# A change to a kernel

A Trainium2 kernel in raw Bass. Each change is traced through the code before it is run; then its result is given, and at the end why.

## The inputs

From the reference program:

~~~python
D_MODEL = 1024
BATCH = 1
SEQ = 512
DEPTH = 2
CHUNK = 64
MIX_WIDTH = D_MODEL
ATT_HEADS = 8
ATT_HEAD_DIM = 64
ATT_WIDTH = ATT_HEADS * ATT_HEAD_DIM
LEFT_CHUNKS = 8
BAND = (LEFT_CHUNKS + 1) * CHUNK
REL_CLIP = 256
RET_HEADS = 4
RET_HEAD_DIM = 128
RET_WIDTH = RET_HEADS * RET_HEAD_DIM
SPLIT_WIDTHS = (ATT_WIDTH, ATT_WIDTH, ATT_WIDTH, ATT_WIDTH,
                RET_WIDTH, RET_WIDTH, RET_WIDTH, RET_WIDTH)
IN_WIDTH = sum(SPLIT_WIDTHS)
EPS = 1e-6
ROPE_BASE = 10000.0
NEG_INF = -1e30
DEPTH_2 = 1
D_MIX = D_MODEL
N_MIXERS = 4
GROUP_W = D_MIX // N_MIXERS
HEAD_DIM = 64
N_HEADS_GROUP = GROUP_W // HEAD_DIM
QK_SCALE = HEAD_DIM ** -0.5
POOL_WINDOWS = (2, 4, 8, 16)
POOL_CH = GROUP_W // len(POOL_WINDOWS)
MAX_WINDOW = 16
RWKV_DECAY_LORA = 64
RWKV_A_LORA = 64
RWKV_GATE_LORA = 128
RWKV_COLS = 3 * GROUP_W + RWKV_DECAY_LORA + RWKV_A_LORA + RWKV_GATE_LORA
RWKV_GN_EPS = 64e-5
GLA_GATE_LORA = 16
GLA_GATE_TAU = 16.0
GLA_COLS = 4 * GROUP_W + GLA_GATE_LORA
def setup_inputs(seed=0):
    out = dict(first_inputs(seed))
    for name, value in second_inputs(seed + 1).items():
        if name != "x":
            out[name + "_2"] = value
    return out
def setup_inputs(seed=0):
    import zlib
    import numpy as np
    out = dict(_drawn_inputs(seed))
    spreads = {}
    factors = {'rel_bias': 6.771,
     'pool_b_2': 8.0,
     'rwkv_w2_2': 2.879,
     'rwkv_k_k_2': 15.825,
     'rwkv_ln_w_2': 2.683,
     'rwkv_ln_b_2': 29.314}
    for name, (base, spread) in spreads.items():
        noise = np.random.default_rng([zlib.crc32(name.encode()), seed]).standard_normal(out[name].shape)
        drawn = base * np.exp(spread * noise) if base else spread * noise
        out[name] = __import__('jax').numpy.asarray(drawn.astype(out[name].dtype))
    for name, factor in factors.items():
        out[name] = (out[name] * factor).astype(out[name].dtype)
    return out
~~~

## The kernel

This version passes the check below. Parts that the changes do not touch are left out, as marked.

~~~python
import itertools
import math
from contextlib import ExitStack
import concourse.bass as bass
import numpy as np
from concourse import mybir
F32 = mybir.dt.float32
F32R = mybir.dt.float32r
I32 = mybir.dt.int32
ALU = mybir.AluOpType
ACT = mybir.ActivationFunctionType
AX_X = mybir.AxisListType.X
P = 128
SEQ = 512
D = 1024
KT = D // P
TT = SEQ // P
CHUNK = 64
# ... lines 19 to 26 left out
G = 256
# ... lines 28 to 31 left out
LEVELS = (64, 32, 16, 8, 4, 2, 1)
ORDER = (32, 16, 8, 4, 2, 1, 64, 128, 256)
HALF_E = math.exp(-0.5)
# ... lines 35 to 43 left out
TIME_BEFORE = {1: 0, 2: 1, MIX_NORM: 2, 4: MIX_NORM, LAST_NORM: 4}
ATT_STEPS = [(j, q) for j in range(ATT_HEADS // 2) for q in range(TT)]
# ... lines 46 to 50 left out
OUT_STEPS = ((0, 1, 0), (0, 1, 1), (1, 1, 0), (0, 0, 0), (0, 0, 1), (1, 1, 1), (1, 0, 0), (1, 0, 1))
COLS = {}
for _name, _n in (("gain0", 8), ("gain1", 8), ("final_gain", 8), ("norm_ffn1", 8), ("norm_mix", 8),
                  ("norm_ffn2", 8), ("norm_final", 8), ("pool_b", 2), ("pool_scale", 2),
                  ("rwkv_mu", 8), ("rwkv_w0", 2), ("rwkv_a0", 2), ("rwkv_k_k", 2), ("rwkv_k_a", 2),
                  ("rwkv_r_k", 2), ("gla_b", 2), ("hgrn_norm", 2), ("gla_norm", 2), ("lb_logits", 2), ("inv_freq", 1)):
    COLS[_name] = (sum(n for _, n in COLS.values()), _n)
N_COLS = sum(n for _, n in COLS.values())
N_SHARED = 128
MIXER = {"same_head": (0, 128), "before": (128, 64), "upto": (192, 64), "pairs": (256, 7 * 128),
         "pairs_ts": (1152, 64), "restart": (1216, 512), "chunk_pairs": (1728, 6 * 64), "chunk_ident": (2112, 64)}
# ... lines 62 to 71 stand in the diff
        ("inverse by S", "Pm,Gv,W1")):
    SHARED_BY.update((_name, _sem) for _name in _names.split(","))
class Signals:
    def __init__(self, nc, ctx, known):
        self.nc, self.ctx, self.known = nc, ctx, known
        self.sems, self.count, self.at, self.bank = {}, {}, {}, {}
# ... lines 78 to 86 left out
    def of(self, name, *key):
        if self.known is None:
            return self.sem(name), 1
        name, value = self.known[(name, *key)]
        return self.sem(name), value
class Engine:
    def __init__(self, e, signals):
        self.e, self.signals, self.last, self.seen = e, signals, None, {}
    def up(self, name, *key, by=1):
        s, sem = self.signals, SHARED_BY.get(name, name)
        s.count[sem] = s.count.get(sem, 0) + by
        s.at[(name, *key)] = self.last = (sem, s.count[sem])
        return s.sem(sem), by
# ... lines 100 to 102 left out
    def before(self):
        return self.signals.sem(self.last[0]), self.last[1]
    def wait_ge(self, sem, value):
        if value > self.seen.get(sem.name, 0):
            self.seen[sem.name] = value
            self.e.wait_ge(sem, value)
# ... lines 109 to 133 left out
        self.nc, self.names, self.at, self.end = nc, names, -(-at // 32) * 32, end
    def room(self, name, *shape, dt=F32):
        self.names[name] = self.names.get(name, 0) + 1
        size = -(-int(np.prod(shape)) * 4 // 32) * 32
        assert self.at + size <= self.end, (name, self.at + size, self.end)
        h = self.nc.alloc_sbuf_tensor_at(f"sb_{name}_{self.names[name]}", [P, *shape], dt, offset=self.at)
        self.at += size
        return h[(slice(None),) * (1 + len(shape))]
X_SYNC = 3
class Memory:
# ... lines 144 to 154 left out
        self.ident = self.shared
# ... lines 156 to 171 left out
        self.banks = [ctx.enter_context(nc.psum_tensor(f"bank{i}", [P, 512], F32)) for i in range(BANKS)]
# ... lines 173 to 175 left out
        for norm, at in ((FFN_NORM[0], self.gates_at), (FFN_NORM[1], self.scores_at)):
# ... lines 177 to 209 left out
    def feed_forward(self, r):
        m = Stage()
        m.h_high, m.h_low = (r.room(part, FT, SEQ, dt=F32R) for part in ("h_high", "h_low"))
        m.gate, m.up = r.room("gate", 2, SEQ), r.room("up", 2, SEQ)
        return m
    def mixers(self, region, rotary_at, xg_at, phase_at, end):
# ... lines 216 to 222 stand in the diff
        m.y_pool = r.room("y_pool", 2, SEQ)
        m.ga = r.room("ga", SEQ)
        m.y_tok = {name: r.room(f"y_{name}", TT, G) for name in ("hgrn", "rwkv", "gla")}
        m.y_feat = {name: flat(m.y_tok[name]).rearrange("p (f t) -> p f t", f=2) for name in ("hgrn", "gla")}
        m.key_sq = flat(m.y_tok["rwkv"]).rearrange("p (f n) -> p f n", f=2)
        first_at = r.at
        m.operands = {}
        for name in ("hgrn", "gla"):
            kq, c2 = r.room(f"kq_{name}", 2, 2, SEQ), r.room(f"c_{name}", 2, SEQ)
            k2, q2 = kq[:, 0], kq[:, 1]
            m.operands[name] = (q2, k2, c2, r.room(f"v_{name}", TT, 512))
# ... lines 234 to 248 left out
        m.mixed = r.room("mixed", 8, SEQ)
        m.shifted = r.room("shifted", 2, SEQ)
        r = region(xg_at, phase_at)
        m.kkE, m.rE, m.bI, m.kI = (r.room(n, 2, SEQ) for n in ("kkE", "rE", "bI", "kI"))
        tok_at = r.at
# ... lines 254 to 259 stand in the diff
        self.scores_at = first_at
        r = region(first_at, kept_at)
        m.M_rk, m.M_rb = (r.room(n, 4, TT * P)[:, :, 0:TT * CHUNK] for n in ("M_rk", "M_rb"))
        m.W2T = r.room("W2T", TT, 2, P)
        y_at = r.at
        two = lambda room: (room[:, :, 0:TT * CHUNK], room[:, :, TT * CHUNK:2 * TT * CHUNK])
# ... lines 266 to 268 left out
        m.Gv = flat(m.y_tok["rwkv"]).rearrange("p (h n) -> p h n", h=4)
        r = region(far_at, kept_at)
        m.W1, m.offset = r.room("W1", TT, G), r.room("offset", TT, G)
        r = region(y_at, kept_at)
        m.y_high, m.y_low = (r.room(n, KT, SEQ, dt=F32R) for n in ("y_high", "y_low"))
        free_k = flat(m.kI)
        m.S, m.S1, *m.fades = (tiles(free_k[:, n * 256:(n + 1) * 256]) for n in range(4))
        m.U = flat(m.kkE).rearrange("p (a b) -> p a b", b=G)
    def columns(self, name):
        at, n = COLS[name]
        return self.cols[:, at:at + n]
    def col(self, name, i, rows=slice(0, P)):
        if name == GAINS[MID_NORM]:
            return self.mid_gain[:, i:i + 1]
        at = COLS[name][0] + i
        return self.cols[rows, at:at + 1]
    def table(self, name):
        at, n = MIXER[name]
        return self.mix.mixer[:, at:at + n]
    def pairs(self, m):
        n = LEVELS.index(m)
        return self.table("pairs")[:, n * P:(n + 1) * P]
    def chunk_pairs(self, m):
        n = LEVELS.index(m) - 1
        return self.table("chunk_pairs")[:, n * CHUNK:(n + 1) * CHUNK]
    def pair_mask(self, m, n_tiles):
        v = halves(self.pairs(m), m, True)
        return v.unsqueeze(1).to_broadcast([P, n_tiles, v.shape[1], m])
class Stage:
    pass
def flat(ap):
    return ap.rearrange("p a b -> p (a b)")
def tiles(ap):
    return ap.rearrange("p (a b) -> p a b", b=P)
def chunks(ap):
    return ap.rearrange("p (a b) -> p a b", b=CHUNK)
def rows_of(c):
    return slice(CHUNK * c, CHUNK * c + CHUNK)
def in_chunk(t):
    return slice(CHUNK * t, CHUNK * t + CHUNK)
def groups_of(ap, b):
    return ap.rearrange("p (a b) -> p a b", b=b)
def over_tiles(ap, n=TT):
    return ap.unsqueeze(1).to_broadcast([P, n, ap.shape[-1]])
def halves(ap, m, right, dims="p (n c) -> p n c"):
    v = ap.rearrange(dims, c=2 * m) if "t" not in dims else ap.rearrange(dims, t=TT, c=2 * m)
    at = slice(m, 2 * m) if right else slice(0, m)
    return v[:, :, at] if len(v.shape) == 3 else v[:, :, :, at]
def by_halves(whole, left, right, size):
    n = 2 * SEQ // (2 * size)
    both = bass.AP(left.tensor, left.offset, [list(left.ap[0]), [2 * size, n], [right.offset + size - left.offset, 2],
                                              [1, size]])
    return whole.rearrange("p (n s c) -> p n s c", s=2, c=size), both
def head_tile(h):
    return slice(64 * (h % 2), 64 * (h % 2) + 64), h // 2
def near_slot(h):
    return 2 * (h % 2) + h // 2
def blk(i):
    return slice(i * P, (i + 1) * P)
# ... lines 328 to 337 left out
def tensor_engine(e, s, mem, units):
    p, of, bank = Engine(e, s), s.of, s.bank
    banks, x = mem.banks, mem.x
    emptied, held, turn, used = [None] * BANKS, set(), [0], [0]
    def take(key, freed_by):
        i = turn[0] % BANKS
        while i in held:
            turn[0] += 1
            i = turn[0] % BANKS
        turn[0] += 1
        if emptied[i]:
            p.wait_ge(*of(*emptied[i]))
        bank[key], emptied[i] = i, freed_by
        return i
# ... lines 352 to 354 left out
        bank[key], emptied[i] = i, freed_by
        held.discard(i)
        return i
    def group(out, pairs, *signal):
        for n, (lhsT, rhs) in enumerate(pairs):
            made = e.matmul(out, lhsT, rhs, start=n == 0, stop=n == len(pairs) - 1)
        if signal:
            made.then_inc(*p.up(*signal))
# ... lines 363 to 391 left out
        two = [(key, take(key, freed_by), next_unit()) for key, freed_by in outs]
# ... lines 393 to 454 left out
    def last_norm():
        n = LAST_NORM
        i = take(("rms", n), None)
        sums = ((("squares pooled", n, KT - 2), mem.square_sum), (("square", n, KT - 1), mem.square[:, (KT - 1) % 2, :]))
        for k, (made, squares) in enumerate(sums):
# ... lines 460 to 473 left out
        for k, sums in enumerate((mem.square_sum, mem.weighed_sum)):
# ... lines 475 to 478 left out
    def mid_spread():
# ... lines 480 to 483 left out
        p.wait_ge(*of("mid scaled"))
# ... lines 485 to 490 left out
    def layer(n):
# ... lines 492 to 504 left out
        def ret_scores(pair, j):
# ... lines 506 to 508 left out
            p.wait_ge(*of("rotated", n, "rk", pair))
            for part in range(2):
                for k in range(2):
# ... lines 512 to 514 left out
                    if part:
                        made.then_inc(*p.up("ret scores", n, 2 * pair + k, j))
# ... lines 517 to 599 left out
        for step, (g, half, pair) in enumerate(OUT_STEPS):
# ... lines 601 to 607 left out
            for f in two:
                for key in range(4):
                    c = blk((f % 2) * 4 + key)
                    p.wait_ge(*(of("ret low", n, TT - 1) if half else of("att low", n, key)))
# ... lines 612 to 630 left out
        for what, f in order[first:AHEAD]:
# ... lines 632 to 635 left out
        for what, f in order[AHEAD + 1:]:
# ... lines 637 to 649 left out
    def mixers():
# ... lines 651 to 658 left out
        def gram(what, two, left, right):
            out = [take((what, h), {"AT": ("XT made", 2, h), "X": ("X made", 2, h)}.get(what, (what, h))) for h in two]
            operand = operand_of[what]
            p.wait_ge(*of(operand, two[0] // 2) if operand == "bI" else of(operand))
            for t in range(TT):
                for c in (0, 1):
                    for h, i in zip(two, out):
# ... lines 666 to 669 left out
                        if t == TT - 1 and c:
                            made.then_inc(*p.up(what + " product", h))
# ... lines 672 to 677 left out
        def linear_attention(name, fill, before_last=None):
            q2, k2, c2, v2 = m.operands[name]
            fill(0)
            p.wait_ge(*of("decay summed", name, 1))
# ... lines 682 to 689 left out
            def scores(n):
                size, x2 = ORDER[n], m.E2[n % 2]
                p.wait_ge(*of("factors", name, n))
                if size <= 64:
                    two = [take(("pairs", name, n, k), ("pairs taken", name, n, k)) for k in range(2)]
                    for g in range(2):
                        for t in range(TT):
                            for k, i in enumerate(two):
# ... lines 698 to 700 left out
                                if g and t == TT - 1:
                                    made.then_inc(*p.up("pairs", name, n, k))
                else:
                    for two in HEAD_PAIRS:
                        out = [take(("pairs", name, n, h), ("far", name, n, h)) for h in two]
                        for k in range(2):
                            for h, i in zip(two, out):
# ... lines 708 to 714 left out
                                if k:
                                    made.then_inc(*p.up("pairs", name, n, h))
# ... lines 717 to 787 left out
        linear_attention("hgrn", fill_hgrn)
# ... lines 789 to 794 left out
        def key_norms():
            i = take(("key norm",), ("key floored",))
            p.wait_ge(*of("key squares"))
            for t in range(TT):
                for f in range(2):
                    at = 4 * t + 2 * f
                    group(banks[i][:, at:at + 2], [(m.key_sq[:, f, blk(t)], mem.table("same_head")[:, 0:P:64])], "key norm")
        def turn_keys():
            for f in range(2):
                i = take(("key turned", f), ("key scaled", f))
# ... lines 805 to 815 stand in the diff
                p.wait_ge(*of("rwkv sigmoid"))
                for j in range(2):
                    group(banks[i][:, j * G:(j + 1) * G], [(m.mixed[:, 7, blk(2 * half + j)], m.lora[:, 1, :])],
                          "gate out", half)
        projections = rwkv_steps()
        def fill_gla(n):
# ... lines 822 to 824 left out
            elif n < 6:
                next(projections)
                if n == 4:
                    key_norms()
                if n in (2, 4):
                    next(projections)
                if n == 5:
# ... lines 832 to 837 stand in the diff
        inverse(m, gram, turn_values)
        p.mark("TensorE at", "recurrence")
        recurrence(m)
    def inverse(m, gram, turn_values):
        def per_chunk(key, freed_by, left, right, out):
# ... lines 843 to 847 left out
        def chunk_of(ap):
            return lambda t, c: ap[rows_of(c), in_chunk(t)]
        whole = lambda b, t, c: b[rows_of(c), in_chunk(t)]
        def turn_operands(t):
            p.wait_ge(*of("kI"))
            for name, pair in (("tokA", (m.kkE, m.kI)), ("tokB", (m.bI, m.mixed[:, 4:6, :]))):
                i = take((name, t), (name, t))
                transposes(i, [pair[n // 2][:, n % 2, blk(t)] for n in range(4)], name + " turned", t)
        def bonus_sums(half):
            i = take(("bonus", half), ("bonus", half))
            p.wait_ge(*of("bonus products"))
            for t in (0, 1):
                for f in range(2):
                    at = 4 * t + 2 * f
                    group(banks[i][:, at:at + 2],
                          [(m.sigma[:, f, blk(2 * half + t)], mem.table("same_head")[:, 0:P:64])], "bonus in", half)
        gram("AT", HEAD_PAIRS[1], m.bI, m.kkE)
        gram("X", HEAD_PAIRS[1], m.kkE, m.bI)
        def gv_product(h):
            v_cols = slice(G + h * 64, G + (h + 1) * 64)
            p.wait_ge(*of("A_ak", h))
            p.wait_ge(*of("tokB", 1))
# ... lines 870 to 923 left out
        for two in HEAD_PAIRS:
# ... lines 925 to 1036 left out
def vector_engine(e, s, mem, units):
    v, of, x = Engine(e, s), s.of, mem.x
    done, used = [0], [0]
    def bank(*key):
        return mem.banks[s.bank[key]]
    def tt(out, a, b, op, *signal):
        v.wait_ge(*v.before())
        e.tensor_tensor(out, a, b, op).then_inc(*v.up(*signal))
    def ts(out, a, s1, s2, op0, op1, *signal):
        v.wait_ge(*v.before())
        e.tensor_scalar(out, a, s1, s2, op0, op1).then_inc(*v.up(*signal))
    def stt(out, a, scalar, b, op0, op1, *signal):
        v.wait_ge(*v.before())
        e.scalar_tensor_tensor(out=out, in0=a, scalar=scalar, in1=b, op0=op0, op1=op1).then_inc(*v.up(*signal))
    def recip(out, in_, *signal):
        v.wait_ge(*v.before())
        e.reciprocal(out, in_).then_inc(*v.up(*signal))
    def reduce(out, in_, *signal):
        v.wait_ge(*v.before())
        e.tensor_reduce(out, in_, AX_X, ALU.add).then_inc(*v.up(*signal))
    def scan(out, data, *signal):
        v.wait_ge(*v.before())
        e.tensor_tensor_scan(out, mem.table("restart"), data, 0.0, ALU.mult, ALU.add).then_inc(*v.up(*signal))
    def memset(out, value, *signal):
        if v.last:
            v.wait_ge(*v.before())
# ... lines 1063 to 1077 left out
    def use(n=1):
# ... lines 1079 to 1143 left out
    def rotary_tables():
# ... lines 1145 to 1149 left out
        v.wait_ge(*v.before())
# ... lines 1151 to 1157 left out
    def layer(n):
# ... lines 1159 to 1244 left out
        def scores(j, q):
# ... lines 1246 to 1248 left out
            for k in range(2):
# ... lines 1250 to 1252 left out
                if 4 * j + q >= 2:
                    before = ATT_STEPS[4 * j + q - 2]
                    v.wait_ge(*of("turned probs", n, 2 * before[0] + k, before[1]))
                v.wait_ge(*v.before())
# ... lines 1257 to 1264 left out
        def values(j):
            v.wait_ge(*of("values", n, j, TT - 1))
            v.wait_ge(*of("inverse rows", n, j))
# ... lines 1268 to 1297 left out
        for step, (g, half, pair) in enumerate(OUT_STEPS):
# ... lines 1299 to 1309 left out
    def feed_forward(w):
# ... lines 1311 to 1324 left out
        for f in range(FT):
# ... lines 1326 to 1329 left out
            v.wait_ge(*of("gate", w, f))
# ... lines 1331 to 1341 left out
    def mixers():
# ... lines 1343 to 1352 left out
        def linear_attention(name, fill, mix, between):
# ... lines 1354 to 1378 left out
            def factors(n):
                exps, k_and_q = by_halves(flat(m.E2[n % 2]), flat(k2), flat(q2), ORDER[n])
# ... lines 1381 to 1389 left out
            def scores(n):
# ... lines 1391 to 1393 left out
                for k in range(2):
                    data = bank("pairs", name, n, k)[:, :].rearrange("p (t n c) -> p t n c", t=2 * TT, c=size)
                    near = flat(m.near[:, 2 * k:2 * k + 2, :]).rearrange("p (t n c) -> p t n c", t=2 * TT, c=2 * size)
                    v.wait_ge(*of("pairs", name, n, k))
                    v.wait_ge(*v.before())
                    e.copy_predicated(near[:, :, :, size:], mem.pair_mask(size, 2 * TT).bitcast(I32),
                                      data).then_inc(*v.up("pairs taken", name, n, k))
# ... lines 1401 to 1414 left out
            def finish():
                squares = groups_of(flat(k2 if name == "hgrn" else mem.square), G)
                v.wait_ge(*of("mixed landed", name, 1))
# ... lines 1418 to 1429 left out
                v.wait_ge(*of("gate bent", name))
# ... lines 1431 to 1463 left out
        def gla_steps():
# ... lines 1465 to 1469 left out
            for f in range(2):
                v.wait_ge(*of("gla gate", f))
                ts(c2[:, f, :], bank("gla gate", f)[:, :], mem.col("gla_b", f), 0.0, ALU.add, ALU.min, "gla low", f)
            for f in range(2):
# ... lines 1474 to 1480 left out
                if f:
                    v.wait_ge(*of("gla logs"))
                    tt(flat(c2), flat(c2), flat(v2[:, 0:2, :]), ALU.subtract, *STEP)
# ... lines 1484 to 1491 left out
        finish_hgrn = linear_attention("hgrn", fill_hgrn, lambda n: None, lambda n: None)
# ... lines 1493 to 1495 left out
        def rwkv_steps():
            for f in range(8):
# ... lines 1498 to 1505 left out
                v.wait_ge(*of("rwkv own", f))
                stt(m.mixed[:, f, 1:], shifted[:, 0:SEQ - 1], mem.col("rwkv_mu", f), m.mixed[:, f, 1:],
                    ALU.mult, ALU.add, "rwkv mixed", f)
                yield
        rr, rk, kk, eI = m.mixed[:, 0:2, :], m.mixed[:, 2:4, :], m.bI, m.rE
# ... lines 1511 to 1521 stand in the diff
                v.wait_ge(*of("key turned", f))
# ... lines 1523 to 1533 stand in the diff
            first_triangles(m, 1)
        projections = rwkv_steps()
        def fill_gla(n):
            if n < 6:
                if n < 2:
# ... lines 1539 to 1544 left out
                    next(projections)
                    if n == 4:
                        floor_norms()
                    next(projections)
            elif n == 8:
                operand_steps()
# ... lines 1551 to 1557 stand in the diff
        v.wait_ge(*of(what + " product", h))
        tt(chunks(out), chunks(bank(what, h)[:, 0:TT * CHUNK]), over_tiles(mask), ALU.mult, what, h)
    def first_triangles(m, h):
        masked("AT", m.AT[:, h, :], h, mem.table("before"))
        for name, what, ap, mask in (("XT", "AT", m.XT, mem.chunk_pairs(1)), ("X", "X", m.X, mem.table("pairs_ts"))):
            v.wait_ge(*of(what + " product", h))
            v.wait_ge(*of(name + " preset", h))
            e.copy_predicated(chunks(ap[:, h, :]), over_tiles(mask).bitcast(I32),
                              chunks(bank(what, h)[:, 0:TT * CHUNK])).then_inc(*v.up(name + " made", 2, h))
    def inverse(m, finish_gla):
        first_triangles(m, 2)
        first_triangles(m, 3)
        finishing = finish_gla()
        def operand_steps():
            rr, rk, eI = m.mixed[:, 0:2, :], m.mixed[:, 2:4, :], m.rE
# ... lines 1573 to 1576 left out
            tt(m.kI, rk, eI, ALU.mult, "kI")
            yield
            for f in range(2):
                stt(m.sigma[:, f, :], rr[:, f, :], mem.col("rwkv_r_k", f), rk[:, f, :], ALU.mult, ALU.mult,
                    "bonus products")
            yield
            tt(m.rE, rr, m.eB, ALU.mult, "rE")
# ... lines 1584 to 1592 left out
        operands = operand_steps()
        for size in (2, 4, 8, 16, 32):
            def update(what, ap, right, h):
                part = halves(ap, size, right)
                v.wait_ge(*of(what + " step", size, h))
# ... lines 1598 to 1627 left out
    def recurrence(m):
# ... lines 1629 to 1651 left out
        def finish_tile(t):
# ... lines 1653 to 1665 left out
            v.wait_ge(*of("gate ready"))
# ... lines 1667 to 1670 left out
            rounded_low(m.y_low[part], tiles(bank("turned y", "rwkv", t)[:, 0:G]), m.y_high[part], "rwkv", t)
# ... lines 1672 to 1723 left out
def scalar_engine(e, s, mem, units, t):
    a, of, x = Engine(e, s), s.of, mem.x
    done, used = [0], [0]
    def bank(*key):
        return mem.banks[s.bank[key]]
    def act(out, in_, *signal, func=ACT.Identity, scale=1.0, bias=0.0, accum=None):
        if a.last:
            a.wait_ge(*a.before())
        e.activation(out, in_, func, bias=bias, scale=scale, accum_out=accum).then_inc(*a.up(*signal))
# ... lines 1733 to 1747 left out
    def use(n=1):
# ... lines 1749 to 1763 left out
    def square(norm, f):
        before = TIME_BEFORE.get(norm)
        x_made(norm, f)
        if before is not None:
            if f == 0:
                a.wait_ge(*of("rms", before))
            elif f == 1:
                a.wait_ge(*of(squares_by(before), before, KT - 1))
            if f == 2 or before == MID_NORM:
                a.wait_ge(*of("rms spread", before))
# ... lines 1774 to 1790 left out
    def mid_root():
# ... lines 1792 to 1795 left out
        a.wait_ge(*of("mid scaled"))
# ... lines 1797 to 1820 left out
    def layer(n):
# ... lines 1822 to 1830 left out
        def product(name, pieces):
            for u in range(KT // 2):
                use()
                for piece in range(pieces):
                    if u == KT // 2 - 1 and piece == pieces - 1:
                        for i in range(TT):
                            if landed(name, i) == name + " landed by S":
                                a.wait_ge(*of(name, n))
                                a.wait_ge(*of("rms side", n))
                                act(m.tok[name][:, i, :], bank(name, n, i)[:, :], landed(name, i), n, i,
                                    scale=mem.inv_rms_t[:, i:i + 1],
# ... lines 1842 to 1864 left out
        def turn_output(i):
            part = (slice(None), slice(None), blk(i))
            a.wait_ge(*of("turned y", n, i))
# ... lines 1868 to 1884 left out
        def turn_probs(j, q):
            keys = (q + 1) * P
            for k in range(2):
                h = 2 * j + k
                a.wait_ge(*of("turned probs", n, h, q))
# ... lines 1890 to 1893 left out
        def spread_inverses(j):
            at = 144 + 8 * (j % 2)
            a.wait_ge(*of("sums inverted", n, j))
# ... lines 1897 to 1924 left out
        for j in range(4):
            a.wait_ge(*of("ag scaled", n, j))
# ... lines 1927 to 1932 left out
        for step, (g, half, pair) in enumerate(OUT_STEPS):
# ... lines 1934 to 1941 left out
    def feed_forward(w):
# ... lines 1943 to 1951 left out
        for f in range(FT):
            b = f % 2
            use(units_at(f))
            a.wait_ge(*of("gate scaled", w, f))
# ... lines 1956 to 1959 left out
    def mixers():
# ... lines 1961 to 1964 left out
        def linear_attention(name, fill):
            q2, k2, c2, v2 = m.operands[name]
            def factor(n):
# ... lines 1968 to 1970 left out
                scale = 1.0 if name == "hgrn" else 1.0 / 16
# ... lines 1972 to 1977 left out
            def scores(n):
# ... lines 1979 to 1982 left out
                for h in HEADS:
                    a.wait_ge(*of("pairs", name, n, h))
# ... lines 1985 to 2001 left out
            for f in range(2):
                a.wait_ge(*of("values", name, f))
                act(m.y_feat[name][:, f, :], bank("values", name, f)[:, :], "values landed", name, f,
                    scale=0.125 if name == "hgrn" else 1.0)
# ... lines 2006 to 2017 left out
                    act(chunks(out[:, h, :]), over_tiles(mem.table("chunk_ident")), name + " preset", h)
        def land_mixed(name):
            a.wait_ge(*of("mixed", name, 1))
# ... lines 2021 to 2023 left out
        def bend_gate(name):
            gate = m.operands[name][3][:, :, G:]
            a.wait_ge(*of(landed("v", TT - 1), name, TT - 1))
            act(gate, gate, "gate bent", name, func=ACT.Sigmoid if name == "hgrn" else ACT.Silu)
        def value_steps(name):
            for u in range(KT // 2):
                use()
                if u == KT // 2 - 1:
                    a.wait_ge(*of("v", name))
                    for i in range(TT):
                        act(m.operands[name][3][:, i, :], bank("v", name, i)[:, :], "v landed by S", name, i,
                            scale=mem.inv_rms_t[:, i:i + 1])
# ... lines 2036 to 2072 left out
        def fill_hgrn(n):
            if n == 0:
# ... lines 2075 to 2077 left out
                for f in range(2):
                    for r in (slice(0, 64), slice(64, 128)):
                        a.wait_ge(*of("pool out", f, r.start))
                        act(m.y_pool[r, f, :], bank("pool out", f, r.start)[r, :], "y pool", f, r.start,
                            scale=mem.col("pool_scale", f, r), bias=small[r, 168 + f:169 + f])
            else:
                next(values_h if n < 3 else others if n < 8 else values_g)
        finish_hgrn = linear_attention("hgrn", fill_hgrn)
        land_mixed("hgrn")
        def rwkv_steps():
            for f in range(8):
# ... lines 2089 to 2092 left out
                act(m.mixed[:, f, :], m.shifted[:, f % 2, :], "rwkv own", f, scale=small[:, 100 + f:101 + f])
                yield
        def square_keys():
            a.wait_ge(*of("rwkv mixed", 3))
            for f in range(2):
                act(m.key_sq[:, f, :], m.mixed[:, 2 + f, :], "key squares", func=ACT.Square, scale=mem.col("rwkv_k_k", f))
        def low_rank_tanh():
            a.wait_ge(*of("rwkv mixed", 6))
            act(m.mixed[0:64, 6, :], m.mixed[0:64, 6, :], "rwkv tanh", func=ACT.Tanh)
        def spread_norms():
            a.wait_ge(*of("key norm"))
            a.wait_ge(*of("key inverse"))
            act(heads(flat(m.key_sq)), small[:, 176:192].unsqueeze(2).to_broadcast([P, 16, 64]), "key spread")
# ... lines 2106 to 2115 stand in the diff
            for f in range(2):
# ... lines 2117 to 2125 stand in the diff
                act(m.g_tok[:, 2 * half:2 * half + 2, :], groups_of(bank("gate out", half)[:, :], G),
                    "g tok", half)
        projections = rwkv_steps()
        def fill_gla(n):
            if n < 2:
# ... lines 2131 to 2134 left out
            elif n < 6:
# ... lines 2136 to 2141 left out
                if n == 4:
                    bend_gate("gla")
                    act(small[:, 250:251], mem.ones[:, 0:1], *STEP, func=ACT.Exp)
                if n in (2, 4):
                    next(projections)
# ... lines 2147 to 2156 stand in the diff
    def inverse(m, finish_gla, land_mixed):
        def land_tokens(t):
            for name, out in (("tokA", m.tokA), ("tokB", m.tokB)):
                a.wait_ge(*of(name + " turned", t))
                act(out[:, t, :], bank(name, t)[:, :], name, t)
# ... lines 2162 to 2164 left out
        def land_bonus(half):
            a.wait_ge(*of("bonus in", half))
            act(mem.small[:, 112 + 8 * half:120 + 8 * half], bank("bonus", half)[:, 0:8], "bonus", half)
        for size in (2, 4, 8, 16, 32):
            def product(h):
                a.wait_ge(*of("Pm product", size, h))
                act(m.Pm[:, h, :], bank("Pm product", size, h)[:, 0:TT * CHUNK], "Pm", size, h)
            product(0)
            product(1)
            for h in HEADS:
                if h + 2 < 4:
                    product(h + 2)
                elif size == 4:
                    land_tokens(h)
                    land_bonus(h - 2)
                elif size == 8:
                    land_tokens(h - 2)
                elif size == 16:
# ... lines 2183 to 2195 left out
    def recurrence(m):
# ... lines 2197 to 2200 left out
        for k, (name, f) in enumerate((name, f) for name in ("hgrn", "gla") for f in range(2)):
            a.wait_ge(*of("turned y", name, f))
            act(m.y_high[:, 2 + k, :], bank("turned y", name, f)[:, :], "y high", name, f,
                scale=mem.col(name + "_norm", f))
# ... lines 2205 to 2214 left out
        def tile_high(i):
            part = (slice(None), slice(6, 8), blk(i))
            a.wait_ge(*of("turned y", "rwkv", i))
            act(m.y_high[part], tiles(bank("turned y", "rwkv", i)[:, 0:G]), "y high", "rwkv", i)
        filler = output_parts()
        n_chunks = SEQ // CHUNK
        for c in range(n_chunks):
            if c < n_chunks - 1:
                if c >= 2:
                    a.wait_ge(*of("S", c - 1))
                for f in range(2):
                    act(m.fades[c % 2][:, f, :], mem.table("same_head"), "faded", c,
                        scale=m.eB[:, f, 64 * c + 63:64 * c + 64])
# ... lines 2228 to 2267 left out
def gpsimd_engine(e, s, mem, t):
    g, of = Engine(e, s), s.of
    STEP = ("GpSimdE step",)
    def tt(out, a, b, op, *signal):
        if g.last:
            g.wait_ge(*g.before())
# ... lines 2274 to 2285 left out
    def layer(n):
# ... lines 2287 to 2300 left out
        gate = m.tok["rg"]
# ... lines 2302 to 2314 left out
    def mixers():
# ... lines 2316 to 2328 left out
        for rows64, f, sums in ((slice(0, 64), 0, m.s2[:, 0]), (slice(64, 128), 0, m.s4[:, 0]),
                                (slice(0, 64), 1, m.s8), (slice(64, 128), 1, m.s16)):
# ... lines 2331 to 2334 left out
        g.wait_ge(*of("key floored"))
# ... lines 2336 to 2338 left out
    def inverse(m):
# ... lines 2340 to 2345 left out
        def gate_steps():
            bonus = mem.small[:, 112:128]
            g.wait_ge(*of("values", "gla", 1))
            for first in (2, 0):
                g.wait_ge(*of("tokB", first + 1))
                g.wait_ge(*of("bonus", 1))
# ... lines 2352 to 2361 left out
        gate = gate_steps()
# ... lines 2363 to 2385 left out
    q, of, x = Engine(e, s), s.of, mem.x
# ... lines 2387 to 2408 left out
        mem, units = Memory(nc, ctx), unit_order(t)
# ... lines 2410 to 2416 left out
def constants():
    f32 = np.float32
    shared = np.zeros((P, N_SHARED), f32)
    shared[:, 0:128] = np.eye(P)
    lin = np.linspace(0.0, 1.0, RET_DIM // 2, dtype=f32)
    inv_freq = np.tile((f32(1.0) / np.power(f32(10000.0), lin)).astype(f32), 2)
    j, i = np.arange(P)[:, None], np.arange(SEQ)[None, :]
    decays = np.zeros((P, RET_HEADS, SEQ), f32)
    for h in range(RET_HEADS):
        log_g = np.log1p(-(2.0 ** (-5.0 - h)))
        decays[:, h] = np.where(i // CHUNK >= j // CHUNK, RET_DIM ** -0.5 * np.exp(np.abs(i - j) * log_g), 0)
    r, c = np.arange(P)[:, None], np.arange(P)[None, :]
    mixer = np.zeros((P, N_MIXER), f32)
    def put(name, a):
        at, n = MIXER[name]
        mixer[:, at:at + n] = a.reshape(a.shape[0], n)
    put("same_head", (r // 64 == c // 64).astype(f32))
    row, col = r % CHUNK, np.arange(CHUNK)[None, :]
    put("before", (row < col).astype(f32))
    put("upto", (row <= col).astype(f32))
    pair = lambda m, s, t: ((s // (2 * m) == t // (2 * m)) & (s // m % 2 == 0) & (t // m % 2 == 1))
    put("pairs", np.stack([pair(m, r, c) for m in LEVELS], 1).astype(f32))
    put("pairs_ts", pair(1, col, row).astype(f32))
    put("chunk_pairs", np.stack([pair(m, row, col) for m in LEVELS[1:]], 1).astype(f32))
    put("chunk_ident", (row == col).astype(f32))
    tokens = np.arange(SEQ)
    put("restart", np.broadcast_to((tokens % CHUNK != 0).astype(f32), (P, SEQ)))
    windows = np.array([[2, 8], [4, 16]])[np.arange(P) // 64]
    count = np.minimum(tokens[None, None, :] + 1, windows[:, :, None])
    return shared, decays, mixer, (1.0 / count).astype(f32), inv_freq
def layouts(inputs):
    a = {k: np.asarray(v) for k, v in inputs.items()}
    def tiles(w, m=P):
# ... lines 2450 to 2455 left out
    out = {"xT": a["x"][0].T.reshape(KT, P, SEQ).transpose(1, 0, 2),
           "positions": np.broadcast_to(a["positions"].astype(np.int32).reshape(1, SEQ), (P, SEQ))}
    w_in = a["w_in"]
    out["w_qk"] = np.stack([tiles(w[:, 0:1024]) for w in w_in])
    out["w_tok"] = np.stack([np.stack([groups(w[:, 512 * g:512 * g + 512])[0] for g in (6, 7, 2)]) for w in w_in])
    out["w_ag"] = np.stack([tiles(w[:, 1536:2048]) for w in w_in])
    paired = np.arange(512).reshape(2, 2, 2, 64).transpose(0, 2, 1, 3).reshape(512)
    out["w_rot"] = np.stack([np.concatenate([tiles(w[:, 2048 + paired]), tiles(w[:, 2560 + paired])]) for w in w_in])
    out["w_out"] = np.stack([tiles(w).reshape(2, 2, 2, P, 2, 512).transpose(0, 4, 1, 3, 2, 5).reshape(2, 2, 2, P, UNIT)
                             for w in a["w_out"]])
    r = a["rel_bias"]
    distance = np.arange(P)[:, None] + (SEQ - P) - np.arange(SEQ)[None, :]
    strips = r[:, :, np.clip(distance, -CLIP, CLIP) + CLIP]
    out["strips"] = strips
    ffn = [(a["ffn1_w_in_2"][0], a["ffn1_w_out_2"][0]), (a["ffn2_w_in_2"][0], a["ffn2_w_out_2"][0])]
    out["w_ffn_in"] = np.stack([np.stack([tiles(w[:, :D_FF]), tiles(w[:, D_FF:])], 1)
                                .reshape(2 * FT, P, UNIT) for w, _ in ffn])
    out["w_ffn_out"] = np.stack([tiles(w) for _, w in ffn])
    out["shared"], out["decays"], out["mixer"], out["inv_count"], inv_freq = constants()
    named = {"inv_freq": inv_freq, "gain0": a["norm_gain"][0], "gain1": a["norm_gain"][1], "final_gain": a["final_gain"],
             "norm_ffn1": a["norm_ffn1_2"], "norm_mix": a["norm_mix_2"], "norm_ffn2": a["norm_ffn2_2"],
             "norm_final": a["norm_final_2"], "pool_b": a["pool_b_2"], "pool_scale": a["pool_scale_2"],
             "rwkv_mu": a["rwkv_mu_2"], "rwkv_w0": a["rwkv_w0_2"], "rwkv_a0": a["rwkv_a0_2"],
             "rwkv_k_k": a["rwkv_k_k_2"], "rwkv_k_a": a["rwkv_k_a_2"], "rwkv_r_k": a["rwkv_r_k_2"],
             "gla_b": a["gla_b_2"], "hgrn_norm": a["hgrn_norm_2"], "gla_norm": a["gla_norm_2"], "lb_logits": a["hgrn_lb_logits_2"]}
    out["cols"] = np.concatenate([named[k].reshape(n, P).T for k, (_, n) in COLS.items()], axis=1)
    w = a["w_in_2"][0]
    feature_cols = ((0, 256), (1280, 2304), (256, 512), (512, 768), (2304, 2560), (2560, 2816))
    out["w_mix_f"] = np.concatenate([tiles(w[:, lo:hi]) for lo, hi in feature_cols])
    out["w_mix_ga"] = tiles(np.pad(w[:, 3328:], ((0, 0), (0, P - 16))))[0]
    out["w_mix_tok"] = np.concatenate([groups(w[:, 768:1280]), groups(w[:, 2816:3328])])
    w = a["w_out_2"][0]
    out["w_mix_out"] = tiles(np.concatenate([w[0:512], w[768:1024]]))
# ... lines 2489 to 2495 stand in the diff
    return {k: np.ascontiguousarray(v) for k, v in out.items()}
def kernel(**inputs):
    import concourse.bacc as bacc
    from concourse.bass_utils import run_bass_kernel_spmd
    arrays = layouts(inputs)
# ... lines 2501 to 2510 left out
~~~

## The check

Each version is built for the chip and then run in the instruction-level simulator with its race detector on. The run must end, and the outputs must be finite and agree with the reference within bounds. A version can fail by a data race, a semaphore race, a deadlock, NaN or inf, wrong values, a read of memory that it has not written, or a refusal by the build. The simulator fills memory that was never written with NaN and refuses most reads of bytes that still belong to an earlier tile.

## Change 1, to the kernel above

~~~diff
--- before.py
+++ after.py
@@ -62,10 +62,10 @@
 N_MIXER = 2176
 SHARED_BY = {}
 for _sem, _names in (
-        ("rwkv operands by T", "sigma in,a gate in,gate out,key norm,key turned,bonus in,tokA turned,tokB turned"),
+        ("rwkv operands by T", "sigma in,sigma summed,a gate in,gate out,key norm,key turned,bonus in,tokA turned,tokB turned"),
         ("rwkv operands by S", "rwkv tanh,rwkv sigmoid,sigma,a gate,g tok,key squares,key spread,rwkv exps,rwkv fades,bonus,tokA,tokB,"
                                "rwkv own,X preset,XT preset"),
-        ("rwkv operands by V", "key floored,key scaled,sigma summed,bI,bonus products,kI,rE,rwkv landed,rwkv mixed"),
+        ("rwkv operands by V", "key floored,key scaled,bI,bonus products,kI,rE,rwkv landed,rwkv mixed"),
         ("inverse by T", "AT product,X product,A_ak product,Gv product,M_rk product,M_rb product,W1 product,"
                          "W2T product,X step,XT step,Pm product"),
         ("inverse by V", "X made,AT,X,XT made,A_ak,M_rk,M_rb,W2T"),
@@ -216,7 +216,7 @@
         m = self.mix = Stage()
         r = region(phase_at, end)
         m.mixer = r.room("mixer", N_MIXER)
-        m.rows = r.room("rows", 2, G)
+        m.rows = r.room("rows", 3, G)
         m.lora = r.room("lora", 2, G)
         m.gla_w2 = r.room("gla_w2", G)
         m.pool_w = r.room("pool_w", 2, 64)
@@ -254,6 +254,7 @@
         m.tokA, m.tokB = r.room("tokA", TT, 512), r.room("tokB", TT, 512)
         r = region(tok_at, phase_at)
         m.sigma, m.cum, m.a_gate, m.tmp = (r.room(n, 2, SEQ) for n in ("sigma", "cum", "a_gate", "tmp"))
+        m.sigma_tok = flat(m.sigma).rearrange("p (t g) -> p t g", g=G)
         m.eB = region(rotary_at, xg_at).room("eB", 2, SEQ)
         kept_at = end - 4 * TT * G
         m.g_tok = region(kept_at, end).room("g_tok", TT, G)
@@ -805,11 +806,27 @@
                 p.wait_ge(*of("key spread"))
                 transposes(i, [flat(m.key_sq)[:, blk(2 * t + f)] for t in range(TT)], "key turned", f)
         def low_rank_gates():
-            for what, r in (("sigma", slice(0, 64)), ("a gate", slice(64, 128))):
-                for f in range(2):
-                    i = take((what, f), (what, f))
-                    p.wait_ge(*of("rwkv tanh"))
-                    group(banks[i][:, :], [(m.lora[r, 0, blk(f)], m.mixed[r, 6, :])], what + " in", f)
+            first_row = mem.ident[:, 0:1].to_broadcast([P, P])
+            for half in range(2):
+                i = take(("sigma", half), ("sigma", half))
+                p.wait_ge(*of("rwkv tanh"))
+                for j in range(2):
+                    group(banks[i][:, j * G:(j + 1) * G],
+                          [(m.mixed[0:64, 6, blk(2 * half + j)], m.lora[0:64, 0, :]), (first_row, m.rows[:, 2, :])],
+                          "sigma in", half)
+            for f in range(2):
+                i = take(("a gate", f), ("a gate", f))
+                group(banks[i][:, :], [(m.lora[64:128, 0, blk(f)], m.mixed[64:128, 6, :])], "a gate in", f)
+        def sum_sigmas():
+            out = [take(("cum", f), ("rwkv exps", f)) for f in range(2)]
+            p.wait_ge(*of("sigma", 1))
+            for t in range(TT):
+                for f, c in ((0, 0), (1, 1), (0, 1), (1, 0)):
+                    at = P * t + CHUNK * c
+                    made = e.matmul(banks[out[f]][:, at:at + CHUNK], m.sigma_tok[rows_of(c), t, blk(f)],
+                                    mem.table("upto")[rows_of(c), :], start=True, stop=True)
+                    if t == TT - 1 and c != f:
+                        made.then_inc(*p.up("sigma summed", f))
         def output_gate():
             for half in range(2):
                 i = take(("gate out", half), ("g tok", half))
@@ -832,6 +849,8 @@
                     p.mark("xg read", MIX_NORM)
             elif n == 6:
                 low_rank_gates()
+            elif n == 7:
+                sum_sigmas()
             elif n == 9:
                 output_gate()
         linear_attention("gla", fill_gla, turn_keys)
@@ -1511,11 +1530,6 @@
         def floor_norms():
             v.wait_ge(*of("key norm"))
             ts(small[:, 176:192], bank("key norm")[:, 0:16], 1e-24, None, ALU.max, ALU.bypass, "key floored")
-        def sum_sigmas(n):
-            if n == 6:
-                for f in range(2):
-                    v.wait_ge(*of("sigma", f))
-                    scan(m.cum[:, f, :], m.sigma[:, f, :], "sigma summed", f)
         def operand_steps():
             by_chunk = lambda ap: ap.rearrange("p (n c) -> p n c", c=CHUNK)
             for f in range(2):
@@ -1523,11 +1537,11 @@
                 stt(kk[:, f, :], rk[:, f, :], mem.col("rwkv_k_k", f), bank("key turned", f)[:, :], ALU.mult, ALU.mult,
                     "key scaled", f)
                 out, keys, fades = (by_chunk(ap[:, f, :]) for ap in (m.kkE, kk, m.eB))
-                v.wait_ge(*of("rwkv fades"))
+                v.wait_ge(*of("rwkv fades", f))
                 tt(out[:, :, 1:], keys[:, :, 1:], fades[:, :, 0:CHUNK - 1], ALU.mult, *STEP)
                 ts(out[:, :, 0:1], keys[:, :, 0:1], 1.0, None, ALU.mult, ALU.bypass, *STEP)
                 v.wait_ge(*of("a gate", 1))
-                v.wait_ge(*of("rwkv exps"))
+                v.wait_ge(*of("rwkv exps", f))
                 tt(m.bI[:, f, :], kk[:, f, :], m.a_gate[:, f, :], ALU.mult, *STEP)
                 stt(m.bI[:, f, :], m.bI[:, f, :], -1.0, eI[:, f, :], ALU.mult, ALU.mult, "bI", f)
             first_triangles(m, 0)
@@ -1551,7 +1565,7 @@
         def mix_gla(n):
             if n < 6:
                 next(projections)
-        finish_gla = linear_attention("gla", fill_gla, mix_gla, sum_sigmas)
+        finish_gla = linear_attention("gla", fill_gla, mix_gla, lambda n: None)
         inverse(m, finish_gla)
         recurrence(m)
     def masked(what, out, h, mask):
@@ -2106,10 +2120,14 @@
         def sigmoids():
             a.wait_ge(*of("rwkv mixed", 7))
             a.wait_ge(*of("xg read", MIX_NORM))
-            for what, out, bias in (("sigma", m.sigma, "rwkv_w0"), ("a gate", m.a_gate, "rwkv_a0")):
-                for f in range(2):
-                    a.wait_ge(*of(what + " in", f))
-                    act(out[:, f, :], bank(what, f)[:, :], what, f, func=ACT.Sigmoid, bias=mem.col(bias, f))
+            for half in range(2):
+                a.wait_ge(*of("sigma in", half))
+                act(m.sigma_tok[:, 2 * half:2 * half + 2, :], groups_of(bank("sigma", half)[:, :], G), "sigma", half,
+                    func=ACT.Sigmoid)
+            for f in range(2):
+                a.wait_ge(*of("a gate in", f))
+                act(m.a_gate[:, f, :], bank("a gate", f)[:, :], "a gate", f, func=ACT.Sigmoid,
+                    bias=mem.col("rwkv_a0", f))
             act(m.mixed[:, 7, :], m.mixed[:, 7, :], "rwkv sigmoid", func=ACT.Sigmoid)
         def key_gains():
             a.wait_ge(*of("keys kept"))
@@ -2117,9 +2135,10 @@
                 act(m.tmp[:, f, :], m.a_gate[:, f, :], "key gain", f, scale=mem.col("rwkv_k_a", f),
                     bias=small[:, 108 + f:109 + f])
         def raise_decays():
-            a.wait_ge(*of("sigma summed", 1))
-            act(m.eB, m.cum, "rwkv fades", func=ACT.Exp, scale=-HALF_E)
-            act(m.rE, m.cum, "rwkv exps", func=ACT.Exp, scale=HALF_E)
+            for f in range(2):
+                a.wait_ge(*of("sigma summed", f))
+                act(m.eB[:, f, :], bank("cum", f)[:, :], "rwkv fades", f, func=ACT.Exp, scale=-HALF_E)
+                act(m.rE[:, f, :], bank("cum", f)[:, :], "rwkv exps", f, func=ACT.Exp, scale=HALF_E)
         def land_gate():
             for half in range(2):
                 a.wait_ge(*of("gate out", half))
@@ -2147,10 +2166,10 @@
             elif n == 6:
                 sigmoids()
             elif n == 7:
-                key_gains()
                 raise_decays()
             elif n == 9:
                 land_gate()
+                key_gains()
         finish_gla = linear_attention("gla", fill_gla)
         inverse(m, finish_gla, land_mixed)
         recurrence(m)
@@ -2489,7 +2508,7 @@
     out["w_mix_out_rwkv"] = tiles(w[512:768], 512).reshape(2, P, 2, 4, P).transpose(
         0, 1, 3, 2, 4).reshape(2, P, UNIT)
     out["rows"] = np.stack([np.broadcast_to(a[k][0], (P, G)) for k in
-                            ("rwkv_ln_w_2", "rwkv_ln_b_2")], axis=1)
+                            ("rwkv_ln_w_2", "rwkv_ln_b_2", "rwkv_w0_2")], axis=1)
     out["lora"] = np.stack([np.concatenate([a["rwkv_w2_2"][0], a["rwkv_a2_2"][0]]), a["rwkv_g2_2"][0]], 1)
     out["gla_w2"] = a["gla_w2_2"][0]
     out["pool_w"] = a["pool_w_2"][0].reshape(2, P, 64).transpose(1, 0, 2)
~~~

### Trace

1. The hunks in order.
- `SHARED_BY`: "sigma summed" moves from VectorE's semaphore to TensorE's.
- `m.rows` grows to [128, 3, 256], 1 KiB more per partition.
- `m.sigma_tok`: a [128, 4, 256] token-major view of the bytes of `m.sigma`.
- `low_rank_gates`: two "sigma" banks, two groups each, bias added by a matmul with `first_row`. New `sum_sigmas`: 16 matmuls into two "cum" banks.
- TensorE `fill_gla`: `sum_sigmas()` at n == 7.
- VectorE: the scan `sum_sigmas` is removed; "rwkv fades" and "rwkv exps" are keyed by f.
- ScalarE: `sigmoids` writes `m.sigma_tok`; `raise_decays` reads the "cum" banks; `key_gains` moves from n == 7 to n == 9.
- `layouts`: `rwkv_w0_2` becomes the third row of "rows".

2. Semaphore names. "sigma summed" is now raised only by TensorE, whose matmuls complete in program order, so a count on the shared semaphore names one point. Keys raised and keys waited for match: ("sigma in", half), ("sigma", half), ("sigma summed", f), ("rwkv fades", f), ("rwkv exps", f). "sigma in" is raised once per group, twice per half, and `s.at` keeps the later count. With c the count before the function, half 0 maps to c+2 and half 1 to c+4, so ScalarE reads each bank only after both groups.

3. Sigma values. lhsT `m.mixed[0:64, 6, blk(2*half+j)]` is [64, 128 tokens] and rhs `m.lora[0:64, 0, :]` is [64, 256]; the output is [128 tokens, 256 features]. `first_row` is column 0 of the identity repeated: row 0 all ones, the rest zero. Its product with `m.rows[:, 2, :]` gives `rows[0, 2, :]`, which is w0, on every token. All 128 partitions of that row hold broadcast w0, so no zero multiplies an unwritten value, given a load that covers the whole of "rows". That load is left out. On whether a step-0 stationary operand is legal, the Trainium skill does not say; this stays an open build risk.

4. Written-bits in the sigma banks. Group j=0: `start=True` clears the bank, writes columns 0–255, and the second matmul adds. Group j=1: `start=True` clears the bits again and writes 256–511, then adds. Group 0 is finished by then and its data stays. The sums are right.

5. Row tiles in the sigma banks. The first matmul of a group uses rows 0–63, the second rows 0–127. They overlap in the array rows, so they are not two disjoint row tiles running side by side. The skill page PSUM — Partial Sum Buffer reports the collision for different row tiles of one tiling mode; this pair mixes two sizes.

6. `sum_sigmas` values. `m.sigma_tok[rows_of(c), t, blk(f)]` is [64 tokens s, 128 features]; "upto" is `row <= col` with `row = r % CHUNK`, so out[feature, j] sums s ≤ j within the chunk, inclusive, as the restart scan did. `at = P*t + CHUNK*c`: t=0 gives 0 and 64, t=2 gives 256 and 320, t=3 gives 384 and 448. Each bank is covered 0–511, feature-major, the layout of the old `m.cum[:, f, :]`. Every matmul has `start=True, stop=True`, so nothing accumulates.

7. Row tiles in the cum banks. Issue order per t: (bank 0, rows 0–63), (bank 1, rows 64–127), (bank 0, rows 64–127), (bank 1, rows 0–63). Does one bank receive two row tiles at once? Per tile the sequence is:
- rows 0–63: #1 bank 0, #4 bank 1, #5 bank 0
- rows 64–127: #2 bank 1, #3 bank 0, #6 bank 1

Neighbours #1/#2, #3/#4 and #5/#6 have different tiles and different banks. Neighbours #2/#3 and #4/#5 share a tile. The same-bank pairs are #1/#3, #2/#4, #3/#5. Matmuls start and end in program order, per the skill page TensorE: Matmul & The Clock Gate. #3 needs new weights in #2's row group and follows #2 through that tile, and #2 ends after #1. So #3's writes come behind #1's, and the same chain holds for #2/#4 through #3 only if #4 does not overtake: #4 follows #1 in its tile and starts after #3 starts, while #3 starts behind #2. No semaphore enforces this; it rests on same-tile matmuls running one after the other.

8. Signals and bank reuse. At t=3 the condition `c != f` fires on (0,1) and (1,0), the last write to bank 0 and to bank 1. ScalarE waits ("sigma summed", f) before both reads, and the bank is freed by ("rwkv exps", f), the second read. While ScalarE reads bank 0, TensorE may still write bank 1, a different bank.

9. Deadlock through `take`. At n == 6 four banks are taken, as before. At n == 7 the two new takes wait on earlier users' releases, and `p.wait_ge(*of("sigma", 1))` waits for ScalarE's n == 6 step. ScalarE's n == 7 step waits for TensorE's n == 7 step. A cycle needs `raise_decays` to stand ahead, on ScalarE, of something TensorE needs before `sum_sigmas`, such as the exponentials behind "factors". Where `fill(n)` is called in each `linear_attention` is left out. The printed lines put each producer at the same or an earlier n than its consumer.

10. Waits that went with the scan. The scan's waits on ("sigma", f) ordered VectorE behind ScalarE's writes of `m.sigma`. VectorE later writes `m.sigma` ("bonus products"). It first waits ("rwkv exps", 1) in `operand_steps`, which follows ("sigma summed", 1), the final TensorE read of `m.sigma_tok`. The write-after-read is closed by that chain. In the other direction, ScalarE's writes of `m.eB` and `m.rE` used to follow VectorE's scan. `sigmoids` waits ("rwkv mixed", 7) from VectorE and "xg read" from TensorE, and `raise_decays` comes later on the same queue with `a.before()` waits. What VectorE touched in those regions between that point and the scan is left out.

11. `key_gains` at n == 9. It waits "keys kept" and writes `m.tmp`. VectorE's `operand_steps` at n == 8 as printed does not read `m.tmp`; its reader in the second `operand_steps` is left out and goes by name through `of`. `m.tmp` lies over the last quarter of `tokB`: tokA and tokB take 16 KiB from `tok_at`, tmp is bytes 12–16 KiB. `land_tokens` writes tokB on ScalarE in `inverse`, after `fill_gla(9)`, so the moved write still precedes it, and TensorE's `turn_operands` waits "kI" first.

12. Weighing. No step reached a certain fault. Values, keys, written-bits and bank releases check out. Possible faults, by order met: a build refusal of `first_row` or of the extra 1 KiB, then a bank conflict in `sum_sigmas`, then a cycle at n == 7. The riskiest new access is the two-tile write into each cum bank, kept apart by the order `((0, 0), (1, 1), (0, 1), (1, 0))`, with readers held by `a.wait_ge(*of("sigma summed", f))`. The version is expected to pass.

Verdict before the run: it passes the check (chance of passing: 66 in 100).

### Result

The version failed with a data race.

~~~text
PsumBankConflict: PSUM bank conflict (core 0): PE WRITE(bank4) and the earlier PE WRITE(bank4) both use PSUM bank 4, partitions 0-31, and nothing orders them: the earlier instruction is PE instruction #5111 and engine PE is only synchronized with PE instructions through #5092. PSUM collision: two Tensor Engine matmuls from different row tiles (stationary operands at SBUF partitions 0 and 64, tiling mode 64x128) write the same PSUM bank quadrant (partitions 0-127 and 0-127) without ordering. The PE array runs different row tiles of one tiling mode concurrently; on trn2 this is NRT error 1004 (PSUM_COLLISION) at 4 or more fp32 columns per matmul and silently wrong sums at 1-2 columns.
Prior Instruction I-6012 :  PE Matmult wait:S[rwkv_operands_by_S]>=14 out=[dt.float32@bank4_set:[[512, 128], [1, 64]]] in=[dt.float32@sb_mixer_1_120_set+192:[[2176, 64], [1, 64]], dt.float32@sb_sigma_1_155_set:[[1024, 64], [1, 128]]] start_tensor_calc=True stop_tensor_calc=True tile_size=(64, 128) tile_position=(0, 0) 
Current Instruction I-6014 :  PE Matmult out=[dt.float32@bank4_set+64:[[512, 128], [1, 64]]] in=[dt.float32@sb_mixer_1_120_set+139456:[[2176, 64], [1, 64]], dt.float32@sb_sigma_1_155_set+65536:[[1024, 64], [1, 128]]] start_tensor_calc=True stop_tensor_calc=True tile_size=(64, 128) tile_position=(64, 0) 
~~~

## Trying a fix

The message names two matmuls of `sum_sigmas` at t = 0: I-6012 (PE #5111, position (0, 0), bank4 columns 0-63) and I-6014 (position (64, 0), columns 64-127). They are first and third in `((0, 0), (1, 1), (0, 1), (1, 0))`, so f = 0 with c = 0, then c = 1. `rows_of(c)` picks the row tile, while `banks[out[f]]` picks the bank by f, so each cum bank receives both tiles. PE is synchronized only through #5092; the alternation argued in step 7 orders nothing. A repair must give each bank one row tile. Choosing the bank by c does so with the same two banks: 2 values of f times 4 tiles times 64 columns fill 512. ScalarE then scatters each bank into its chunks, and VectorE must wait for both banks.

~~~diff
--- before.py
+++ after.py
@@ -819,13 +819,13 @@
                 group(banks[i][:, :], [(m.lora[64:128, 0, blk(f)], m.mixed[64:128, 6, :])], "a gate in", f)
         def sum_sigmas():
-            out = [take(("cum", f), ("rwkv exps", f)) for f in range(2)]
+            out = [take(("cum", c), ("rwkv exps", c)) for c in range(2)]
             p.wait_ge(*of("sigma", 1))
             for t in range(TT):
-                for f, c in ((0, 0), (1, 1), (0, 1), (1, 0)):
-                    at = P * t + CHUNK * c
-                    made = e.matmul(banks[out[f]][:, at:at + CHUNK], m.sigma_tok[rows_of(c), t, blk(f)],
+                for f, c in ((0, 0), (0, 1), (1, 0), (1, 1)):
+                    at = CHUNK * (TT * f + t)
+                    made = e.matmul(banks[out[c]][:, at:at + CHUNK], m.sigma_tok[rows_of(c), t, blk(f)],
                                     mem.table("upto")[rows_of(c), :], start=True, stop=True)
-                    if t == TT - 1 and c != f:
-                        made.then_inc(*p.up("sigma summed", f))
+                    if t == TT - 1 and f:
+                        made.then_inc(*p.up("sigma summed", c))
         def output_gate():
             for half in range(2):
@@ -1538,9 +1538,9 @@
                     "key scaled", f)
                 out, keys, fades = (by_chunk(ap[:, f, :]) for ap in (m.kkE, kk, m.eB))
-                v.wait_ge(*of("rwkv fades", f))
+                v.wait_ge(*of("rwkv fades", 1))
                 tt(out[:, :, 1:], keys[:, :, 1:], fades[:, :, 0:CHUNK - 1], ALU.mult, *STEP)
                 ts(out[:, :, 0:1], keys[:, :, 0:1], 1.0, None, ALU.mult, ALU.bypass, *STEP)
                 v.wait_ge(*of("a gate", 1))
-                v.wait_ge(*of("rwkv exps", f))
+                v.wait_ge(*of("rwkv exps", 1))
                 tt(m.bI[:, f, :], kk[:, f, :], m.a_gate[:, f, :], ALU.mult, *STEP)
                 stt(m.bI[:, f, :], m.bI[:, f, :], -1.0, eI[:, f, :], ALU.mult, ALU.mult, "bI", f)
@@ -2136,8 +2136,9 @@
                     bias=small[:, 108 + f:109 + f])
         def raise_decays():
-            for f in range(2):
-                a.wait_ge(*of("sigma summed", f))
-                act(m.eB[:, f, :], bank("cum", f)[:, :], "rwkv fades", f, func=ACT.Exp, scale=-HALF_E)
-                act(m.rE[:, f, :], bank("cum", f)[:, :], "rwkv exps", f, func=ACT.Exp, scale=HALF_E)
+            for c in range(2):
+                a.wait_ge(*of("sigma summed", c))
+                sums = chunks(bank("cum", c)[:, :])
+                act(tiles(flat(m.eB))[:, :, in_chunk(c)], sums, "rwkv fades", c, func=ACT.Exp, scale=-HALF_E)
+                act(tiles(flat(m.rE))[:, :, in_chunk(c)], sums, "rwkv exps", c, func=ACT.Exp, scale=HALF_E)
         def land_gate():
             for half in range(2):
~~~

Bank c now sees only the row tile starting at partition 64c, so no two tiles share a bank. Column 64(4f+t) matches row 4f+t of the eight 128-token tiles that ScalarE writes, and key 1 covers both banks because ScalarE raises its counts in order. Two banks and the signal counts stay as before. The remaining risk is a fault after the stop, in the moved `key_gains` or in accesses the removed scan used to order; passing is likelier than not. Chance of passing: 80 in 100.

The patched version passed the check.

The run confirms the cure: each cum bank now takes one row tile, and no hidden second fault appeared; it was not run on a chip. VectorE's f = 0 work now waits for both banks, so the change's handover by f is given up; sums and bank count stay. "A repair must give each bank one row tile" is too strong: a semaphore wait between the two tiles' matmuls would do as well.

## Why change 1 failed

The Trainium skill, PSUM — Partial Sum Buffer, decides it: different row tiles may not access one bank at once, disjoint columns do not help, and software has to synchronise them. Before the change, a VectorE scan made these sums, and the old `low_rank_gates` gave each row tile banks of its own.

On a chip, overlapping writes of this width raise the collision error by that page. Whether this interleaved order really overlaps there was not run.

The trace in hindsight. Step 7 found the reported pair, #1/#3, and then argued it away: "So #3's writes come behind #1's". It stretched in-order start and end into mutual exclusion on a bank, through a chain across #2. The skill's TensorE page, which it cited, shows matmuls of different row tiles overlapping while in order. The step itself conceded "No semaphore enforces this", yet step 12 called the two-tile write "kept apart by the order".

The printed loop showed the fault before the run: for one f, `rows_of(0)` and `rows_of(1)` both write `banks[out[f]]`, and the waits, those in `take` and `p.wait_ge(*of("sigma", 1))`, all stand before the loop. Step 5 had already named the rule that this breaks.

Step 7's list of same-bank pairs omits #4/#6. Step 11 is wrong on size: `m.tmp` at 12–16 KiB covers the last half of `tokB` (8–16 KiB), not its last quarter. The build risks of step 12 did not occur: the patched version keeps `first_row` and the larger `m.rows`, and it built.

To carry over. When a change adds matmuls whose operands start at different partitions (here 0 and 64, both 64 rows), list row tile and bank for each, and treat two different row tiles of one tiling mode writing one bank quadrant without a semaphore wait or an explicit drain between them as a conflict. A matmul to another bank placed in between is not synchronisation.
